# A change to a kernel

A Trainium2 kernel in raw Bass for eight cores. Each change is traced through the code before it is run; then its result is given, and at the end why.

## The inputs

From the reference program:

~~~python
D_MODEL = 1024
BATCH = 1
SEQ = 256
DEPTH = 1
ATTN_HEADS = 8
ATTN_HEAD_DIM = 64
ATTN_W = ATTN_HEADS * ATTN_HEAD_DIM
ROT_DIM = ATTN_HEAD_DIM // 4
ROPE_THETA = 500000.0
MOBA_BLOCK = 256
MOBA_TOPK = 3
MOBA_Q_CHUNK = 32
MLSTM_HEADS = 4
MLSTM_HEAD_DIM = 128
MLSTM_W = MLSTM_HEADS * MLSTM_HEAD_DIM
MLSTM_CHUNK = 64
CONV_WIDTH = 4
PEER_HEADS = 8
PEER_N_KEYS = 128
PEER_N_EXPERTS = PEER_N_KEYS * PEER_N_KEYS
PEER_KEY_DIM = 256
PEER_HALF = PEER_KEY_DIM // 2
PEER_TOPK = 16
PEER_TOKEN_CHUNK = 128
EPS = 1e-6
IN_SPLITS = (ATTN_W, ATTN_W, ATTN_W, MLSTM_W, MLSTM_W, MLSTM_W, MLSTM_W,
             MLSTM_HEADS, MLSTM_HEADS, D_MODEL, D_MODEL)
IN_COLS = sum(IN_SPLITS)
kernel_name = "hybrid_moba_mlstm_peer_block"
_drawn_inputs = setup_inputs
def setup_inputs(seed: int = 0) -> dict:
    key = jax.random.key(seed)
    ks = jax.random.split(key, 24)
    D = D_MODEL
    nrm = lambda k, shape, s: jax.random.normal(k, shape, jnp.float32) * s
    gain = lambda k, shape: 1.0 + 0.02 * jax.random.normal(k, shape, jnp.float32)
    return {
        "x": nrm(ks[0], (BATCH, SEQ, D), 1.0),
        "mix_norm_w": gain(ks[1], (D,)),
        "w_in": nrm(ks[2], (D, IN_COLS), D ** -0.5),
        "q_norm_w": gain(ks[3], (ATTN_HEAD_DIM,)),
        "k_norm_w": gain(ks[4], (ATTN_HEAD_DIM,)),
        "conv_w": nrm(ks[5], (CONV_WIDTH, 2 * MLSTM_W), CONV_WIDTH ** -0.5),
        "conv_b": nrm(ks[6], (2 * MLSTM_W,), 0.01),
        "igate_b": nrm(ks[7], (MLSTM_HEADS,), 0.1),
        "fgate_b": 3.0 + jax.random.uniform(ks[8], (MLSTM_HEADS,), jnp.float32, 0.0, 3.0),
        "mlstm_norm_w": gain(ks[9], (MLSTM_W,)),
        "w_attn_branch": nrm(ks[10], (ATTN_W, D), ATTN_W ** -0.5),
        "w_mlstm_branch": nrm(ks[11], (MLSTM_W, D), MLSTM_W ** -0.5),
        "merge_b": nrm(ks[12], (2, D), 0.01),
        "w_out": nrm(ks[13], (D, D), D ** -0.5),
        "ffn_norm_w": gain(ks[14], (D,)),
        "peer_w_query": nrm(ks[15], (D, PEER_HEADS * PEER_KEY_DIM), D ** -0.5),
        "peer_keys_1": nrm(ks[16], (PEER_HEADS, PEER_N_KEYS, PEER_HALF), PEER_HALF ** -0.5),
        "peer_keys_2": nrm(ks[17], (PEER_HEADS, PEER_N_KEYS, PEER_HALF), PEER_HALF ** -0.5),
        "peer_w_down": nrm(ks[18], (PEER_N_EXPERTS, D), D ** -0.5),
        "peer_w_up": nrm(ks[19], (PEER_N_EXPERTS, D), 0.5),
    }
def setup_inputs(seed=0):
    import zlib
    import numpy as np
    out = dict(_drawn_inputs(seed))
    spreads = {}
    factors = {'q_norm_w': 5.434,
     'k_norm_w': 4.594,
     'conv_b': 3.701,
     'igate_b': 64.0,
     'mlstm_norm_w': 2.921,
     'merge_b': 6.482}
    for name, (base, spread) in spreads.items():
        noise = np.random.default_rng([zlib.crc32(name.encode()), seed]).standard_normal(out[name].shape)
        drawn = base * np.exp(spread * noise) if base else spread * noise
        out[name] = __import__('jax').numpy.asarray(drawn.astype(out[name].dtype))
    for name, factor in factors.items():
        out[name] = (out[name] * factor).astype(out[name].dtype)
    return out
~~~

## The kernel

This version passes the check below. Parts that the changes do not touch are left out, as marked.

~~~python
from contextlib import ExitStack
import numpy as np
import concourse.bass as bass
from concourse import mybir
CORES = 8
T, D = 256, 1024
OWN = T // CORES
FIRST = T - OWN
TT, KD = T // 128, D // 128
AH, AD = 8, 64
MH, MD = 4, 128
PAIRS = AH // 2
ROT = AD // 4
CONV = 4
HALO = 2 * OWN
PH, NK, TOPK = 8, 128, 16
GROUPS, GH = 2, PH // 2
EPS = 1e-6
BIG = 1e30
LOWEST = -3.4028234663852886e38
COL = {}
_at = 0
for _n, _w in (("aq", 512), ("ak", 512), ("av", 512), ("mq", 512), ("mk", 512), ("mv", 512),
               ("mo", 512), ("mi", MH), ("mf", MH), ("ga", D), ("gm", D)):
    COL[_n] = _at
    _at += _w
CHUNKS = [("mk", 0), ("mq", 0), ("mv", 0), ("ak", 0), ("aq", 0), ("av", 0), ("mo", 0), ("ga", 0), ("ga", 1),
          ("gm", 0), ("gm", 1), ("wab", 0), ("wmb", 0), ("wo", 0), ("wo", 1),
          ("wq", 0), ("wq", 1), ("wq", 2), ("wq", 3)]
KV = ("mk", "mv", "ak", "av")
BRANCH = ("wab", "wmb")
INDEX = {_c: _i for _i, _c in enumerate(CHUNKS)}
KV_ORDER = [_c for _c in CHUNKS if _c[0] in KV]
OWN_ORDER = [_c for _c in CHUNKS if _c[0] not in KV]
CE = 4096
UE = CE // 2
UNIT_COLS = UE // KD
BLOCKS = {_n: 2 if _n in BRANCH or _n == "mq" else 1 for _n, _ in OWN_ORDER}
RING = 6
POOL_LO = 704
EXPERT = 2 * D
GRING = RING * CE // EXPERT
GATHERS = GROUPS * TOPK
VEC = {}
_at = 0
for _n, _w in (("mixw", KD), ("ffw", KD), ("cw", CONV * 2 * MH), ("cb", 2 * MH), ("mnw", MH), ("mb", 2 * KD),
               ("qnw", 1), ("knw", 1)):
    VEC[_n] = _at
    _at += _w
NVEC = _at
CON = {}
_at = 0
for _n, _w in (("tri", TT * OWN), ("sel", OWN), ("iota", TOPK)):
    CON[_n] = (_at, _w)
    _at += _w
NCON = _at
LAST = GATHERS - 3
COLS = D // GH
PIECES = [("down", LAST + k, 0, D) for k in range(3)] + [("up", LAST + k, D, D) for k in range(2)]
PIECES += [("col%d" % j, GATHERS - 1, D + COLS * j, COLS) for j in range(GH)]
SPREADS = 3
FILL = {LAST - 3: (512,), LAST - 2: (512, 512), LAST - 1: (512,) * 5, LAST: (256,)}
GF = 32
GHALF = 64
MISC = {_n: _i for _i, _n in enumerate(("r", "krot0", "krot1", "kss", "qss", "qrot", "gb", "S0", "S1", "ST",
                                        "num", "PT", "PV", "hss", "x2ss", "sc0", "sc1"))}
ROOTS = {"r": 2, "kss": 3, "qss": 4, "hss": 5, "x2ss": 6}
def build(nc, a, out):
    f32, f32r, u32 = mybir.dt.float32, mybir.dt.float32r, mybir.dt.uint32
    ALU, ACT, AXX = mybir.AluOpType, mybir.ActivationFunctionType, mybir.AxisListType.X
    keep = ExitStack()
    sems = {}
    def S(name):
        if name not in sems:
            sems[name] = keep.enter_context(nc.semaphore(name))
        return sems[name]
    def sb(name, shape, dt=f32):
        return keep.enter_context(nc.sbuf_tensor(name, shape, dt))
    class Link:
        def __init__(self, eng, name):
            self.eng, self.sem, self.n = eng, S(name), 0
        def mark(self, ins):
            self.n += 1
            ins.then_inc(self.sem, 1)
        def settle(self):
            self.eng.wait_ge(self.sem, self.n)
        def __call__(self, ins):
            self.mark(ins)
            self.settle()
    with keep:
# ... lines 91 to 113 left out
        rcol = sb("rcol", [128, 2 * TT])
        hbuf = sb("hbuf", [128, KD * HALO])
        xown = sb("xown", [128, KD, OWN])
        nat = sb("nat", [128, 2, 2 * 128])
# ... lines 118 to 122 left out
        arow = sb("arow", [128, 4, 2])
        aT = sb("aT", [128, PAIRS, OWN])
        hm = sb("hm", [128, 3, MH * OWN])
        mos = sb("mos", [128, MH * OWN])
        gate = sb("gate", [128, 2 * KD, OWN])
        yT = sb("yT", [128, 2, KD, OWN])
        rb2 = sb("rb2", [128, OWN])
        kv = keep.enter_context(nc.psum_tensor("kv", [128, 4, 512], f32))
        own = keep.enter_context(nc.psum_tensor("own", [128, 2, 512], f32))
        misc = keep.enter_context(nc.psum_tensor("misc", [128, 2, 512], f32))
# ... lines 133 to 148 left out
        result = nat[:].rearrange("p i n -> p (i n)")[:, 0:D // GH]
        acc = kv[:, 0, 0:D // GH]
# ... lines 151 to 158 left out
        pq = va[:, 0, :].rearrange("p (k t) -> p k t", t=OWN)
        cosw, rotw = mkbuf[:, 3 * T:4 * T], hm[:, 0, :]
        pscale = ksq[:, 0:2 * T]
        sel4 = gate[0:MH].rearrange("p k t -> p (k t)").rearrange("p (h n) -> p h n", h=MH)
        con4 = yT[0:MH].rearrange("p i k t -> p i (k t)")
        grow = mkbuf[0:MH, 0:3 * T].rearrange("p (i t) -> p i t", i=3)
        hown = hbuf[:].rearrange("p (k t) -> p k t", k=KD)
        h2 = hbuf[:, 0:KD * OWN].rearrange("p (k t) -> p k t", k=KD)
        x2sq, x2 = yT[:, 1], gate[:, 0:KD, :]
        rI, rLF, rTMP = range(3)
        rG, rNM, rT = rI, rLF, rTMP
# ... lines 170 to 179 left out
        total = vmf[:, 480:482]
        last_rows = vmf[:, 482:482 + len(PIECES)].bitcast(u32)
        spread = vmf[:, 512:512 + SPREADS * OWN].rearrange("p (i t) -> p i t", i=SPREADS)
        def const(name):
            at, w = CON[name]
            return con[:, at:at + w]
        def vcol(name, i=0, n=1):
            return vec[:, VEC[name] + i:VEC[name] + i + n]
        def bank(name):
            return misc[:, MISC[name] % 2, :]
        def own_place(o):
            return kv[:, 1, :] if o % 3 == 2 else own[:, o % 3, :]
        def raw_unit(u):
            n = INDEX[KV_ORDER[u // 2]]
            return ring[:, n % RING, UE * (u % 2):UE * (u % 2) + UE]
        def by_pair(ap):
            return ap.rearrange("p (h t) -> p h t", h=4)
        blk = keep.enter_context(nc.Block())
        @blk.sync
        def _(sp):
            def chunk(n):
                if n >= RING:
                    old = CHUNKS[n - RING]
                    if old[0] in KV:
                        u = 2 * KV_ORDER.index(old) + 2
                        sp.wait_ge(S("lo_dve"), u)
                        sp.wait_ge(S("lo_pool"), u)
                    else:
                        sp.wait_ge(S("own_done"), OWN_ORDER.index(old) + 1)
                for i in range(2):
                    sp.dma_start(ring[:, n % RING, UE * i:UE * i + UE], a["weights"][n, i]).then_inc(
                        S("raw%d_%d" % (n % RING, i)), 16)
            sp.dma_start(pack[:], a["pack"]).then_inc(S("pack_loaded"), 16)
            sp.dma_start(xT[:], a["xT"]).then_inc(S("x_loaded"), 16)
            for n in range(3):
                chunk(n)
            sp.dma_start(gbias[:], a["gbias"]).then_inc(S("gates_loaded"), 16)
            sp.dma_start(con4, a["con4"]).then_inc(S("gates_loaded"), 16)
            sp.dma_start(sel4, a["sel4"]).then_inc(S("gates_loaded"), 16)
            sp.dma_start(smask[0:OWN], a["smask"]).then_inc(S("con_loaded"), 16)
            sp.wait_ge(S("angles_blank"), 2)
            for i in range(2):
                sp.dma_start(angles[AD * i:AD * i + ROT], a["angles"]).then_inc(S("con_loaded"), 16)
            for n in range(3, len(CHUNKS)):
                if CHUNKS[n] == ("wq", 2):
                    sp.wait_ge(S("st_done"), 1)
                    sp.dma_start(mkbuf[:, 0:2 * PH * NK], a["keysT"]).then_inc(S("keys_loaded"), 16)
                chunk(n)
            sp.wait_ge(S("result"), 1)
            sp.dma_start(out[0:64], result[0:64]).then_inc(S("stored0"), 16)
            sp.wait_ge(S("result"), 2)
            sp.dma_start(out[64:128], result[64:128]).then_inc(S("stored1"), 16)
            sp.wait_ge(S("stored0"), 16)
            sp.wait_ge(S("stored1"), 16)
        @blk.gpsimd
        def _(pool):
            P = nc.gpsimd
            link = Link(pool, "pool_link")
            def lo(u):
                pool.wait_ge(S("w_hi"), u + 1)
                if u >= 2:
                    pool.wait_ge(S("unit_done"), u - 1)
                P.tensor_tensor(wlo[:, u % 2, 0:POOL_LO], raw_unit(u)[:, 0:POOL_LO], whi[:, u % 2, 0:POOL_LO].bitcast(f32),
                                ALU.subtract).then_inc(S("lo_pool"), 1)
            P.memset(eps[:], EPS).then_inc(S("eps_ready"), 1)
            P.memset(meanD[:], 1.0 / D).then_inc(S("ones_ready"), 1)
            P.memset(ones[:], 1.0).then_inc(S("ones_ready"), 1)
            P.memset(meanM[:], 1.0 / MD).then_inc(S("ones_ready"), 1)
            for i, blank in enumerate((1.0, 0.0)):
                P.memset(angles[:, i, :], blank).then_inc(S("angles_blank"), 1)
            P.memset(upk[:, :, 0:CONV - 1], 0.0).then_inc(S("pad_ready"), 1)
            lo(0)
            pool.wait_ge(S("x_squared"), 1)
            for n in (4, 2, 1):
                link(P.tensor_tensor(sq[:, 0:n], sq[:, 0:n], sq[:, n:2 * n], ALU.add))
            pool.sem_inc(S("x_sq_summed"), 1)
            lo(1)
            lo(2)
            lo(3)
            lo(4)
            pool.wait_ge(S("k_sigmoid"), 1)
            P.tensor_tensor(cvk, cvk, sgk, ALU.mult).then_inc(S("k_silu"), 1)
            pool.wait_ge(S("q_sigmoid"), 1)
            P.tensor_tensor(cvq[:], cvq[:], sgq[:], ALU.mult).then_inc(S("q_silu"), 1)
            for u in (5, 6, 7):
                lo(u)
            pool.wait_ge(S("rotary_weighted"), 2)
            pool.wait_ge(S("kv_taken"), 6)
            P.tensor_tensor(by_pair(kc), by_pair(kn), cosw.unsqueeze(1).broadcast_to([128, PAIRS, T]),
                            ALU.mult).then_inc(S("k_cos"), 1)
            pool.wait_ge(S("h2_ready"), 2)
            pool.wait_ge(S("r2_ready"), 1)
            r2 = rb2[:].unsqueeze(1).broadcast_to([128, KD, OWN])
            for j in range(GH):
                P.tensor_tensor(h2rep[:, :, j, :], h2, r2, ALU.mult).then_inc(S("h2_repeated"), 1)
            for i in range(GATHERS):
                grp, k = divmod(i, TOPK)
                slot = (i + EXPERT_SLOT0) % GRING
                if i % 8 == 0:
                    pool.wait_ge(S("experts_ready"), i // 8 + 1)
                if i == 0:
                    pool.wait_ge(S("own_done"), len(OWN_ORDER) - 2)
                if i == RING * 2 - 4:
                    pool.wait_ge(S("own_done"), len(OWN_ORDER))
                if i >= GRING:
                    pool.wait_ge(S("up_done"), i - GRING + 1)
                if i < LAST:
                    P.indirect_dma_start(gring[:, slot, :], None, a["experts"],
                                         bass.IndirectOffsetOnAxis(ap=expert[:, grp, k:k + 1], axis=0)).then_inc(S("row%d" % slot), 16)
            for col, (name, i, at, n) in enumerate(PIECES):
                P.indirect_dma_start(gring[:, (i + EXPERT_SLOT0) % GRING, at:at + n], None, a["experts"].rearrange("n (b d) -> (n b) d", d=n),
                                     bass.IndirectOffsetOnAxis(ap=last_rows[:, col:col + 1], axis=0)).then_inc(S("%s_of%d" % (name, i)), 16)
        @blk.scalar
        def _(act):
            A = nc.scalar.activation
            def root(name, dst, src):
                act.wait_ge(S("misc_full"), MISC[name] + 1)
                A(dst, src, ACT.Sqrt, bias=eps[0:dst.shape[0], :]).then_inc(S("root"), 1)
            def hi(u):
                n = INDEX[KV_ORDER[u // 2]]
                act.wait_ge(S("raw%d_%d" % (n % RING, u % 2)), 16 * (n // RING + 1))
                if u >= 2:
                    act.wait_ge(S("unit_done"), u - 1)
                    act.wait_ge(S("lo_dve"), u - 1)
                    act.wait_ge(S("lo_pool"), u - 1)
                A(whi[:, u % 2, :], raw_unit(u), ACT.Copy).then_inc(S("w_hi"), 1)
            def to_turn(name, j=0):
                o = OWN_ORDER.index((name, j))
                act.wait_ge(S("own_done"), o + 1)
                if o >= 2:
                    act.wait_ge(S("turned"), o - 1)
                n = 128 * BLOCKS[name]
                A(nat[:, o % 2, 0:n], own_place(o)[:, 0:n], ACT.Copy).then_inc(S("to_turn"), 1)
            act.wait_ge(S("eps_ready"), 1)
            A(rb2[:, 0:1], eps[:], ACT.Sqrt)
            for k in range(KD):
                act.wait_ge(S("x_weighted"), k + 1)
                A(xhi[:, k, :], xw[:, k, :], ACT.Copy).then_inc(S("x_hi"), 1)
            act.wait_ge(S("raw0_0"), 16)
            for i in range(2):
                half = slice(UE // 2 * i, UE // 2 * i + UE // 2)
                A(whi[:, 0, half], raw_unit(0)[:, half], ACT.Copy).then_inc(S("w_hi0"), 1)
            act.wait_ge(S("w_hi0"), 2)
            act.sem_inc(S("w_hi"), 1)
            act.wait_ge(S("x_loaded"), 16)
            A(scr[:], xTf, ACT.Square).then_inc(S("x_squared"), 1)
            hi(1)
# ... lines 327 to 329 left out
            hi(3)
            to_turn("mq")
            hi(4)
            act.wait_ge(S("k_conv"), 1)
            act.wait_ge(S("r_ready"), 1)
            A(sgk, cvk, ACT.Sigmoid).then_inc(S("k_sigmoid"), 1)
            hi(5)
            act.wait_ge(S("q_conv"), 1)
            A(sgq[:], cvq[:], ACT.Sigmoid).then_inc(S("q_sigmoid"), 1)
            hi(6)
            act.wait_ge(S("gates_read"), 1)
            A(grow[:, rTMP, :], grow[:, rTMP, :], ACT.Exp, scale=-1.0).then_inc(S("f_exp"), 1)
            act.wait_ge(S("f_exp"), 1)
            A(grow[:, rTMP, :], grow[:, rTMP, :], ACT.Ln, bias=1.0).then_inc(S("f_ln"), 1)
            hi(7)
            act.wait_ge(S("kv_taken"), 6)
            act.wait_ge(S("k_silu"), 1)
            A(ksq, kn, ACT.Square).then_inc(S("k_squared"), 1)
            to_turn("aq")
            act.wait_ge(S("own_taken"), OWN_ORDER.index(("aq", 0)) + 1)
            A(qn[:, 1, :], qn[:, 0, :], ACT.Square).then_inc(S("q_squared"), 1)
            act.wait_ge(S("con_loaded"), 48)
            for j in range(1, PAIRS):
                A(smask[OWN * j:OWN * j + OWN], smask[0:OWN], ACT.Copy).then_inc(S("mask_ready"), 1)
            root("kss", pscale, bank("kss"))
            root("qss", qn[:, 2, :], bank("qss")[:, 0:PAIRS * OWN])
            to_turn("mo")
            act.wait_ge(S("decay_sum"), 1)
            A(decay, decay, ACT.Exp).then_inc(S("decay_exp"), 1)
            A(floor, floor, ACT.Exp).then_inc(S("decay_exp"), 1)
            to_turn("ga", 0)
            act.wait_ge(S("s_max"), 1)
            for i in range(2):
                A(p[:, i, :], p[:, i, :], ACT.Exp, bias=arow[:, 1, i:i + 1], scale=AD ** -0.5,
# ... lines 364 to 366 left out
            A(rb2[:, 0:1], eps[:], ACT.Sqrt)
            to_turn("gm", 1)
            root("hss", hm[:, 0, :], bank("hss")[:, 0:MH * OWN])
            act.wait_ge(S("own_taken"), OWN_ORDER.index(("mo", 0)) + 1)
            A(mos[:], mos[:], ACT.Sigmoid).then_inc(S("mo_sigmoid"), 1)
            to_turn("wab")
            for i, name in enumerate(("ga", "gm")):
                act.wait_ge(S("own_taken"), OWN_ORDER.index((name, 1)) + 1)
                gg = gate[:, KD * i:KD * i + KD, :]
                A(gg, gg, ACT.Sigmoid).then_inc(S("gate_sigmoid"), 1)
            A(rb2[:, 0:1], eps[:], ACT.Sqrt)
            to_turn("wmb")
            to_turn("wo", 0)
            to_turn("wo", 1)
            root("x2ss", rb2[:], bank("x2ss")[:, 0:OWN])
            to_turn("wq", 0)
            to_turn("wq", 1)
            act.wait_ge(S("xrep_full"), 1)
            A(xrep, xrp.rearrange("p b n -> p (b n)"), ACT.Copy).then_inc(S("xrep_ready"), 1)
            to_turn("wq", 2)
            to_turn("wq", 3)
            for grp in range(GROUPS):
                act.wait_ge(S("top_ready"), grp + 1)
                A(g[:, grp, :], g[:, grp, :], ACT.Exp, accum_out=total[:, grp:grp + 1]).then_inc(S("g_exp"), 1)
            for i in range(GATHERS):
                act.wait_ge(S("dot"), i + 1)
                A(acted[:, i:i + 1], dots[:, i:i + 1], ACT.Gelu).then_inc(S("gelu"), 1)
        @blk.vector
        def _(dve):
            V = nc.vector
            link = Link(dve, "dve_link")
            def lo(u):
                dve.wait_ge(S("w_hi"), u + 1)
                if u >= 2:
                    dve.wait_ge(S("unit_done"), u - 1)
                V.tensor_tensor(wlo[:, u % 2, POOL_LO:], raw_unit(u)[:, POOL_LO:], whi[:, u % 2, POOL_LO:].bitcast(f32),
                                ALU.subtract).then_inc(S("lo_dve"), 1)
            def full(name):
                dve.wait_ge(S("misc_full"), MISC[name] + 1)
                return bank(name)
            def free(ins):
                ins.then_inc(S("misc_free"), 1)
            def took(ins):
                ins.then_inc(S("own_taken"), 1)
            def own_bank(name, j=0, cols=4 * OWN):
                o = OWN_ORDER.index((name, j))
                dve.wait_ge(S("turned"), o + 1)
                return own_place(o)[:, 256:256 + cols]
            def evac_kv(u):
                dve.wait_ge(S("unit_done"), u + 1)
                src = kv[:, 2 * (u % 2):2 * (u % 2) + 2, 0:T]
                name, half = KV_ORDER[u // 2][0], u % 2
                if name in ("mk", "ak"):
                    dst = upk[:, 2 * half:2 * half + 2, CONV - 1:] if name == "mk" else by_pair(kn)[:, 2 * half:2 * half + 2, :]
                    V.tensor_tensor(dst, src, rb[:].unsqueeze(1).broadcast_to([128, 2, T]), ALU.mult).then_inc(S("kv_taken"), 1)
                else:
                    dst = (vm if name == "mv" else va)[:, :, UNIT_COLS * half:UNIT_COLS * half + UNIT_COLS]
                    link.mark(V.tensor_scalar(dst[:, 0, :], src[:, 0, :], rcol[:, 0:1], None, ALU.mult))
                    V.tensor_scalar(dst[:, 1, :], src[:, 1, :], rcol[:, 2:3], None, ALU.mult).then_inc(S("kv_taken"), 1)
            for i in range(2):
                for j in range(2):
                    V.memset(headmean[AD * i:AD * i + AD, AD * j:AD * j + AD], 1.0 / AD if i == j else 0.0).then_inc(S("headmean_ready"), 1)
            for table in (ident, rot):
                V.memset(table[:], 0.0).then_inc(S("tables_blank"), 1)
# ... lines 431 to 441 left out
            link.mark(V.reciprocal(rcol[:], rcol[:]))
            link(V.reciprocal(rb[:, T - HALO:], rb[:, T - HALO:]))
            V.tensor_tensor(hown, xw[:, :, T - HALO:], rb[:, T - HALO:].unsqueeze(1).broadcast_to([128, KD, HALO]),
                            ALU.mult).then_inc(S("hown_ready"), 1)
            free(V.reciprocal(rb[:, 0:T - HALO], rb[:, 0:T - HALO]))
            dve.wait_ge(S("misc_free"), 1)
            dve.sem_inc(S("r_ready"), 1)
# ... lines 449 to 452 left out
            dve.wait_ge(S("tables_blank"), 2)
            for j in range(GH):
                at = slice(OWN * j, OWN * j + OWN)
                V.tensor_copy(ident[at, at], const("sel")[at]).then_inc(S("ident_ready"), 1)
            dve.wait_ge(S("ident_ready"), GH)
            half = ROT // 2
            ident2, rot2 = (m[:].rearrange("p (i n) -> p i n", i=2) for m in (ident, rot))
            link.mark(V.tensor_scalar(rot2[:, :, 0:half], ident2[:, :, half:ROT], -1.0, None, ALU.mult))
            link(V.tensor_copy(rot2[:, :, half:ROT], ident2[:, :, 0:half]))
            V.tensor_scalar(rotw, rot[:], vcol("knw"), None, ALU.mult).then_inc(S("rotary_weighted"), 1)
            dve.wait_ge(S("pad_ready"), 1)
            dve.wait_ge(S("kv_taken"), 2)
            for tap in range(CONV):
                for h in range(MH):
                    src = upk[:, h, tap:tap + T]
                    w = vcol("cw", 2 * MH * tap + MH + h)
                    if tap == 0:
                        ins = V.tensor_scalar(cvk[:, h, :], src, w, vcol("cb", MH + h), ALU.mult, ALU.add)
                    else:
                        ins = V.scalar_tensor_tensor(out=cvk[:, h, :], in0=src, scalar=w, in1=cvk[:, h, :], op0=ALU.mult, op1=ALU.add)
                    link.mark(ins)
                link.settle()
            dve.sem_inc(S("k_conv"), 1)
            V.tensor_scalar(cosw, angles[:, 0, :], vcol("knw"), None, ALU.mult).then_inc(S("rotary_weighted"), 1)
            lo(4)
            evac_kv(2)
            evac_kv(3)
            src = own_bank("mq", cols=MH * HALO).rearrange("p (i h t) -> p i h t", i=2, h=MH)
            link(V.tensor_copy(upq[:, :, 0:CONV], src[:, 0, :, OWN - CONV:]))
            took(V.tensor_copy(upq[:, :, CONV:], src[:, 1]))
            dve.wait_ge(S("own_taken"), 1)
            wide = [128, MH, OWN]
            for tap in range(CONV):
                src = upq[:, :, tap + 1:tap + 1 + OWN]
                w = vcol("cw", 2 * MH * tap, MH).unsqueeze(2).broadcast_to(wide)
                if tap == 0:
                    link(V.tensor_tensor(cvq[:], src, w, ALU.mult))
                    link(V.tensor_tensor(cvq[:], cvq[:], vcol("cb", 0, MH).unsqueeze(2).broadcast_to(wide), ALU.add))
                else:
                    link(V.tensor_tensor(tq[:], src, w, ALU.mult))
                    link(V.tensor_tensor(cvq[:], cvq[:], tq[:], ALU.add))
            dve.sem_inc(S("q_conv"), 1)
            lo(5)
            dve.wait_ge(S("gates_loaded"), 48)
            dve.wait_ge(S("gates_full"), 1)
            src = own[:, 1, :]
            for r, at in ((rI, 0), (rLF, GF)):
                link.mark(V.tensor_copy(grow[:, r, :], src[at:at + MH, 0:T]))
            link.settle()
            for r, at in ((rI, GHALF), (rLF, GHALF + GF)):
                link.mark(V.tensor_tensor(grow[:, r, :], grow[:, r, :], src[at:at + MH, 0:T], ALU.add))
            link.settle()
            for r in (rI, rLF):
                link.mark(V.tensor_tensor(grow[:, r, :], grow[:, r, :], rb[0:MH, :], ALU.mult))
            link.settle()
# ... lines 508 to 514 left out
            lo(7)
            took(V.tensor_copy(qn[:, 0, :], own_bank("aq")))
            for i in range(2):
                free(V.tensor_tensor(by_pair(kr)[:, 2 * i:2 * i + 2, :], full("krot%d" % i).rearrange("p (h t) -> p h t", h=2),
# ... lines 519 to 551 left out
            V.tensor_tensor(qn[:, 3, :], qn[:, 1, :], qn[:, 2, :], ALU.add).then_inc(S("q_ready"), 1)
            src = full("gb")
            link.mark(V.tensor_copy(gcol[:], src[:, 0:TT * MH].rearrange("p (t h) -> p t h", t=TT)))
            rows = src[:, 8:8 + 2 * MH * OWN].rearrange("p (h i t) -> p i h t", h=MH, i=2)
            link.mark(V.tensor_copy(by_pair(floor), rows[:, 1]))
            for i in range(TT):
# ... lines 558 to 571 left out
            def take_gate(name, j):
                at = (0 if name == "ga" else KD) + 4 * j
                took(V.tensor_tensor(gate[:, at:at + 4, :], by_pair(own_bank(name, j)),
                                     vcol("mb", at, 4).unsqueeze(2).broadcast_to([128, 4, OWN]), ALU.add))
# ... lines 576 to 596 left out
            dve.wait_ge(S("misc_free"), MISC["num"] + 1)
            V.tensor_tensor(hm[:, 2, :], hm[:, 1, :], hm[:, 1, :], ALU.mult).then_inc(S("hm_squared"), 1)
            free(V.tensor_copy(pT.rearrange("p a b q -> p (a b q)"), full("PT")))
            take_gate("gm", 0)
# ... lines 601 to 618 left out
            dve.wait_ge(S("own_taken"), OWN_ORDER.index(("wmb", 0)) + 1)
            V.tensor_tensor(yT[:, 0], yT[:, 0], yT[:, 1], ALU.add).then_inc(S("y_ready"), 1)
            ffw = vcol("ffw", 0, KD).unsqueeze(2).broadcast_to([128, KD, OWN])
            for j in range(2):
                half = slice(4 * j, 4 * j + 4)
                took(V.tensor_tensor(x2[:, half, :], by_pair(own_bank("wo", j)), xown[:, half, :], ALU.add))
                dve.wait_ge(S("own_taken"), OWN_ORDER.index(("wo", j)) + 1)
                V.tensor_tensor(h2[:, half, :], x2[:, half, :], ffw[:, half, :], ALU.mult).then_inc(S("h2_ready"), 1)
            link(V.tensor_tensor(x2sq, x2, x2, ALU.mult))
            V.tensor_reduce(rb2[:], x2sq.rearrange("p k t -> p t k"), AXX, ALU.add).then_inc(S("x2_squared"), 1)
# ... lines 629 to 632 left out
            def take_queries(j):
                took(V.tensor_tensor(pq[:, 4 * j:4 * j + 4, :], by_pair(own_bank("wq", j)),
                                     rb2[:].unsqueeze(1).broadcast_to([128, 4, OWN]), ALU.mult))
            EIGHT = TOPK // 2
            def decode(grp, r, side):
# ... lines 638 to 644 left out
                link(V.tensor_tensor(hits, rank[:, 0, :, eight].unsqueeze(3).broadcast_to(shape),
                                     const("iota")[:, 0:side].unsqueeze(1).unsqueeze(1).broadcast_to(shape), ALU.is_equal))
                link(V.tensor_tensor(hits, hits, rank[:, 1, :, 0:side].unsqueeze(2).broadcast_to(shape), ALU.mult))
                link(V.tensor_reduce(picked[:, :, eight], hits, AXX, ALU.add))
                ins = V.scalar_tensor_tensor(out=expert[:, grp, eight], in0=picked[:, 0, eight], scalar=float(NK), in1=picked[:, 1, eight],
                                             op0=ALU.mult, op1=ALU.add)
                if (grp, r) == (GROUPS - 1, 1):
                    link(ins)
                    for col, (name, i, at, n) in enumerate(PIECES):
                        k = i % TOPK
                        link.mark(V.tensor_scalar(last_rows[:, col:col + 1], expert[:, grp, k:k + 1], (EXPERT // n).bit_length() - 1, at // n,
                                                  ALU.logical_shift_left, ALU.bitwise_or))
                    link.settle()
                    dve.sem_inc(S("experts_ready"), 1)
                else:
                    ins.then_inc(S("experts_ready"), 1)
            def sums(grp, side):
                shape = [128, side, side]
                all_pairs = cand[:, grp, 0:side * side]
                link(V.tensor_tensor(all_pairs.rearrange("p (i j) -> p i j", i=side), val[:, grp, 0, 0:side].unsqueeze(2).broadcast_to(shape),
                                     val[:, grp, 1, 0:side].unsqueeze(1).broadcast_to(shape), ALU.add))
                return all_pairs
            def eight_best(grp, r):
                eight = slice(EIGHT * r, EIGHT * r + EIGHT)
                for b in range(2):
                    link.mark(V.max(val[:, grp, b, eight], score[:, grp, b, :]))
                link.settle()
                for b in range(2):
                    link.mark(V.max_index(key[:, grp, b, eight], val[:, grp, b, eight], score[:, grp, b, :]))
                link.settle()
# ... lines 675 to 692 left out
            def gates(grp):
                dve.wait_ge(S("g_exp"), grp + 1)
                link(V.reciprocal(total[:, grp:grp + 1], total[:, grp:grp + 1]))
                link(V.tensor_scalar(g[:, grp], g[:, grp], total[:, grp:grp + 1], None, ALU.mult))
            take_queries(0)
            take_queries(1)
            choose(0)
            take_queries(2)
            take_queries(3)
            choose(1)
            gates(0)
            gates(1)
            def weigh(i):
                grp, k = divmod(i, TOPK)
                dve.wait_ge(S("gelu"), i + 1)
                if i >= SPREADS:
                    dve.wait_ge(S("up_done"), i - SPREADS + 1)
                V.tensor_scalar(spread[:, i % SPREADS, :], const("sel"), acted[:, i:i + 1], g[:, grp, k:k + 1], ALU.mult, ALU.mult).then_inc(S("spread"), 1)
            dve.wait_ge(S("xrep_ready"), 1)
            for i in range(GATHERS):
                slot = (i + EXPERT_SLOT0) % GRING
                if i < LAST:
                    dve.wait_ge(S("row%d" % slot), 16 * (i // GRING + 1))
                else:
                    dve.wait_ge(S("down_of%d" % i), 16)
                down = gring[:, slot, 0:D]
                V.scalar_tensor_tensor(out=down, in0=down, scalar=1.0, in1=xrep, op0=ALU.mult, op1=ALU.mult,
                                       accum_out=dots[:, i:i + 1]).then_inc(S("dot"), 1)
                weigh(i)
            for half in range(2):
                rows = slice(64 * half, 64 * half + 64)
                dve.wait_ge(S("half_done"), half + 1)
                V.tensor_copy(result[rows], acc[rows]).then_inc(S("result"), 1)
        @blk.tensor
        def _(pe):
            mm = nc.tensor.matmul
            def use(name):
                if MISC[name] >= 2:
                    pe.wait_ge(S("misc_free"), MISC[name] - 1)
                return bank(name)
            def filled(ins):
                ins.then_inc(S("misc_full"), 1)
            def unit_products(u, pairs):
                name = KV_ORDER[u // 2][0]
                parts = {"w": (whi, wlo), "x": (xhi, xlo)}
                for i in range(2):
                    at = slice(128 * i, 128 * i + 128)
                    dst = kv[:, 2 * (u % 2) + i, 0:T]
                    for wl, xl in pairs:
                        w, x = parts["w"][wl][:, u % 2, :].rearrange("p (k n) -> p k n", k=KD), parts["x"][xl]
                        if u == 0 and i == 0 and xl == 1:
                            pe.wait_ge(S("x_lo"), KD)
                        for k in range(KD):
                            if u == 0 and i == 0 and (wl, xl) == (0, 0):
                                pe.wait_ge(S("x_hi"), k + 1)
                                pe.wait_ge(S("w_hi0"), 1 + k // (KD // 2))
                            f = dict(start=k == 0 and (wl, xl) == (0, 0), stop=k == KD - 1 and wl == 1)
                            if name in ("mk", "ak"):
                                last = mm(dst, w[:, k, at], x[:, k, :], **f)
                            else:
                                last = mm(dst, x[:, k, at], w[:, k, :], **f)
                return last
            def unit_high(u):
                if u >= 2:
                    pe.wait_ge(S("kv_taken"), u - 1)
                if u:
                    pe.wait_ge(S("w_hi"), u + 1)
                unit_products(u, ((0, 0), (0, 1)))
            def unit_low(u):
                pe.wait_ge(S("lo_dve"), u + 1)
                pe.wait_ge(S("lo_pool"), u + 1)
                unit_products(u, ((1, 0),)).then_inc(S("unit_done"), 1)
            def unit(u):
                unit_high(u)
                unit_low(u)
            def own_chunk(name, j=0):
                o, n = OWN_ORDER.index((name, j)), INDEX[name, j]
                for i in range(2):
                    pe.wait_ge(S("raw%d_%d" % (n % RING, i)), 16 * (n // RING + 1))
                if o == 2:
                    pe.wait_ge(S("kv_taken"), 7)
                if o >= 3:
                    pe.wait_ge(S("own_taken"), o - 2)
                slices = 4 if name in BRANCH else KD
                w = ring[:, n % RING, :].rearrange("p (k b j c) -> p k j b c", k=slices, j=GH, c=128)
                for k in range(slices):
                    if name == "wab":
                        acts = [aT[:, k, :]]
                    elif name == "wmb":
                        acts = [hm[:, 1, OWN * k:OWN * k + OWN]]
                    elif name == "wo":
                        acts = [yT[:, 0, k, :]]
                    elif name == "wq":
                        acts = [h2[:, k, :]]
                    elif name == "mq":
                        acts = [hown[:, k, 0:OWN], hown[:, k, OWN:]]
                    else:
                        acts = [hown[:, k, OWN:]]
                    for i, x in enumerate(acts):
                        at = slice(128 * i, 128 * i + 128 * w.shape[3])
                        for t in range(GH):
                            last = mm(own_place(o)[OWN * t:OWN * t + OWN, at], x, w[:, k, t], start=k == 0 and i == 0, stop=k == slices - 1 and i == len(acts) - 1)
                last.then_inc(S("own_done"), 1)
            def turn(name, j=0):
                o = OWN_ORDER.index((name, j))
                pe.wait_ge(S("to_turn"), o + 1)
                for b in range(BLOCKS[name]):
                    last = nc.tensor.transpose(own_place(o)[:, 256 + 128 * b:384 + 128 * b], nat[:, o % 2, 128 * b:128 * b + 128], ident[:])
                last.then_inc(S("turned"), 1)
            pe.wait_ge(S("pack_loaded"), 16)
            dst = own[:, 1, :]
            for k in range(KD // 2):
                for half in range(2):
                    pe.wait_ge(S("x_weighted"), k + 1 + KD // 2 * half)
                    for i, at in enumerate((GHALF * half, GHALF * half + GF)):
                        kk = k + KD // 2 * half
                        last = mm(dst[at:at + MH, 0:T], gw[:, kk, MH * i:MH * i + MH], xw[:, kk, :], start=k == 0, stop=k == KD // 2 - 1)
            last.then_inc(S("gates_full"), 1)
            unit_high(0)
            unit_low(0)
            unit_high(1)
            pe.wait_ge(S("ones_ready"), 3)
            pe.wait_ge(S("x_sq_summed"), 1)
            dst = use("r")
            mm(dst[:, 0:T], meanD[:], sq[:, 0, :], start=True, stop=True)
            for i in range(TT):
                last = mm(dst[:, T + 2 * i:T + 2 * i + 2], sq[:, 0, 128 * i:128 * i + 128], meanD[:, 0:2], start=True, stop=True)
            filled(last)
            unit_low(1)
            pe.wait_ge(S("hown_ready"), 1)
            own_chunk("mq")
            unit(2)
            pe.wait_ge(S("ident_ready"), GH)
            turn("mq")
            for u in (3, 4, 5):
                unit(u)
# ... lines 829 to 832 left out
            for i in range(2):
                filled(mm(use("krot%d" % i), rotw, kn[:, 512 * i:512 * i + 512], start=True, stop=True))
            turn("aq")
            unit(6)
# ... lines 837 to 839 left out
            for i in range(2):
                head = headmean[:, AD * i:AD * i + OWN]
                for j in range(PAIRS):
                    last = mm(dst[OWN * j:OWN * j + OWN, T * i:T * i + T], head, ksq[:, T * j:T * j + T], start=True, stop=True)
            filled(last)
            pe.wait_ge(S("q_squared"), 1)
            filled(mm(use("qss")[:, 0:PAIRS * OWN], headmean[:], qn[:, 1, :], start=True, stop=True))
            unit(7)
            own_chunk("mo")
            pe.wait_ge(S("q_normed"), 1)
            filled(mm(use("qrot")[:, 0:PAIRS * OWN], rot[:], qn[:, 0, :], start=True, stop=True))
            pe.wait_ge(S("gate_rows"), 1)
            dst = use("gb")
            for i in range(TT):
                mm(dst[:, MH * i:MH * i + MH], grow[:, rG, 128 * i:128 * i + 128], ident[0:MH, 0:MH], start=True, stop=True)
            for h in range(MH):
                last = mm(dst[:, 8 + 2 * OWN * h:8 + 2 * OWN * (h + 1)].rearrange("p (i t) -> p i t", i=2), sel4[:, h, :],
                          grow[:, rNM:rT + 1, FIRST:], start=True, stop=True)
            filled(last)
# ... lines 859 to 862 left out
            for i in range(2):
                dst = use("S%d" % i)
                rows = slice(AD * i, AD * i + AD)
                for j in range(PAIRS):
                    last = mm(dst[OWN * j:OWN * j + OWN, 0:T], qn[rows, 3, OWN * j:OWN * j + OWN], kT[rows, T * j:T * j + T], start=True, stop=True)
                filled(last)
            own_chunk("ga", 1)
# ... lines 870 to 922 left out
            def scores(grp):
                pe.wait_ge(S("keys_loaded"), 16)
                pe.wait_ge(S("own_taken"), OWN_ORDER.index(("wq", 2 * grp + 1)) + 1)
                dst = use("sc%d" % grp)
                for b in range(2):
                    for j in range(GH):
                        h = GH * grp + j
                        last = mm(dst[OWN * j:OWN * j + OWN, NK * b:NK * b + NK], pq[:, 2 * h + b, :], keysT[:, b, h, :], start=True, stop=True)
                filled(last)
# ... lines 932 to 941 left out
            scores(0)
            pe.wait_ge(S("h2_repeated"), GH)
            for k in range(KD):
                last = mm(xrp[:, k // 4, 128 * (k % 4):128 * (k % 4) + 128], h2rep[:, k].rearrange("p r t -> p (r t)"), ident[:],
# ... lines 946 to 953 left out
            for i in range(GATHERS):
# ... lines 955 to 960 left out
                for j in range(GH):
# ... lines 962 to 965 left out
                    if i == GATHERS - 1 and j % 2:
                        last.then_inc(S("half_done"), 1)
                if i < GATHERS - 1:
                    last.then_inc(S("up_done"), 1)
# ... lines 970 to 972 left out
def shape_constants(core):
# ... lines 974 to 981 left out
    con = {
        "tri": mask.T.reshape(TT, 128, OWN).transpose(1, 0, 2).reshape(128, TT * OWN),
        "sel": np.tile(np.eye(OWN, dtype=np.float32), (GH, 1)),
        "iota": np.tile(np.arange(TOPK, dtype=np.float32), (128, 1)),
# ... lines 986 to 992 left out
def kernel(**inputs):
# ... lines 994 to 996 left out
    def columns(name, j):
        if name in KV or name in ("mq", "aq", "mo", "ga", "gm"):
            at = COL[name] + 512 * j
            return a["w_in"][:, at:at + 512]
        if name in BRANCH:
            return a["w_attn_branch" if name == "wab" else "w_mlstm_branch"]
        return a["w_out" if name == "wo" else "peer_w_query"][:, 512 * j:512 * j + 512]
    def chunk(name, j):
        w = columns(name, j)
        w = w.reshape(-1, 128, w.shape[1]).transpose(1, 0, 2)
        if name in KV:
            w = w.reshape(128, KD, 2, UNIT_COLS).transpose(0, 2, 1, 3)
        return w.reshape(128, 2, UE).transpose(1, 0, 2)
    def rows(v):
        return v.reshape(-1, 128).T
    gw = a["w_in"][:, COL["mi"]:COL["mi"] + 2 * MH].reshape(KD, 128, 2 * MH).transpose(1, 0, 2).reshape(128, 2 * MH * KD)
    vec = {"mixw": rows(a["mix_norm_w"]), "ffw": rows(a["ffn_norm_w"]), "cw": rows(a["conv_w"].reshape(-1)), "cb": rows(a["conv_b"]),
           "mnw": rows(a["mlstm_norm_w"]), "mb": rows(a["merge_b"].reshape(-1)),
           "qnw": np.tile(a["q_norm_w"], 2)[:, None], "knw": np.tile(a["k_norm_w"], 2)[:, None]}
# ... lines 1016 to 1030 left out
    aps = {n: nc.dram_tensor("in_" + n, v.shape, mybir.dt.from_np(v.dtype), kind="ExternalInput").ap() for n, v in maps[0].items()}
    out = nc.dram_tensor("out", (GH * OWN, D // GH), mybir.dt.float32, kind="ExternalOutput").ap()
# ... lines 1033 to 1037 left out
~~~

## The check

Each version is built for the chip and then run in the instruction-level simulator with its race detector on. The run must end, and the outputs must be finite and agree with the reference within bounds. A version can fail by a data race, a semaphore race, a deadlock, NaN or inf, wrong values, a read of memory that it has not written, or a refusal by the build. The simulator fills memory that was never written with NaN and refuses most reads of bytes that still belong to an earlier tile. The race detector takes semaphore waits and drains, with what follows from them, as order. Queue order serves between TensorE's matmuls and transposes, except in the row-tile case below; on another engine it does not order a compute instruction's write after an earlier compute instruction's read, whatever the distance. It also counts as data races, when nothing orders them, two engines on one PSUM bank and 32-partition quadrant, reads included; two matmuls from different row tiles of one tiling mode into one bank and quadrant; and two Pool instructions in which different Q7 cores both read or both write the same 16 partitions, the cores being counted from each operand's start partition. A wait on an engine's compute instruction covers its earlier compute instructions. Most reads of SBUF or PSUM bytes last written under another tensor's name are refused, padding included.

## Change 1, to the kernel above

~~~diff
--- before.py
+++ after.py
@@ -59,7 +59,7 @@
 PIECES = [("down", LAST + k, 0, D) for k in range(3)] + [("up", LAST + k, D, D) for k in range(2)]
 PIECES += [("col%d" % j, GATHERS - 1, D + COLS * j, COLS) for j in range(GH)]
 SPREADS = 3
-FILL = {LAST - 3: (512,), LAST - 2: (512, 512), LAST - 1: (512,) * 5, LAST: (256,)}
+FILL = {LAST - 3: (512,), LAST - 2: (512, 512), LAST - 1: (512,) * 5}
 GF = 32
 GHALF = 64
 MISC = {_n: _i for _i, _n in enumerate(("r", "krot0", "krot1", "kss", "qss", "qrot", "gb", "S0", "S1", "ST",
@@ -225,9 +225,9 @@
                     sp.wait_ge(S("st_done"), 1)
                     sp.dma_start(mkbuf[:, 0:2 * PH * NK], a["keysT"]).then_inc(S("keys_loaded"), 16)
                 chunk(n)
-            sp.wait_ge(S("result"), 1)
+            sp.wait_ge(S("result0"), 1)
             sp.dma_start(out[0:64], result[0:64]).then_inc(S("stored0"), 16)
-            sp.wait_ge(S("result"), 2)
+            sp.wait_ge(S("result1"), 1)
             sp.dma_start(out[64:128], result[64:128]).then_inc(S("stored1"), 16)
             sp.wait_ge(S("stored0"), 16)
             sp.wait_ge(S("stored1"), 16)
@@ -391,6 +391,8 @@
             for i in range(GATHERS):
                 act.wait_ge(S("dot"), i + 1)
                 A(acted[:, i:i + 1], dots[:, i:i + 1], ACT.Gelu).then_inc(S("gelu"), 1)
+            act.wait_ge(S("half_done"), 1)
+            A(result[0:64], acc[0:64], ACT.Copy).then_inc(S("result0"), 1)
         @blk.vector
         def _(dve):
             V = nc.vector
@@ -477,7 +479,7 @@
             lo(4)
             evac_kv(2)
             evac_kv(3)
-            src = own_bank("mq", cols=MH * HALO).rearrange("p (i h t) -> p i h t", i=2, h=MH)
+            src = own_bank("mq", cols=MH * HALO).rearrange("p (h i t) -> p i h t", i=2, h=MH)
             link(V.tensor_copy(upq[:, :, 0:CONV], src[:, 0, :, OWN - CONV:]))
             took(V.tensor_copy(upq[:, :, CONV:], src[:, 1]))
             dve.wait_ge(S("own_taken"), 1)
@@ -719,10 +721,8 @@
                 V.scalar_tensor_tensor(out=down, in0=down, scalar=1.0, in1=xrep, op0=ALU.mult, op1=ALU.mult,
                                        accum_out=dots[:, i:i + 1]).then_inc(S("dot"), 1)
                 weigh(i)
-            for half in range(2):
-                rows = slice(64 * half, 64 * half + 64)
-                dve.wait_ge(S("half_done"), half + 1)
-                V.tensor_copy(result[rows], acc[rows]).then_inc(S("result"), 1)
+            dve.wait_ge(S("half_done"), 2)
+            V.tensor_copy(result[64:128], acc[64:128]).then_inc(S("result1"), 1)
         @blk.tensor
         def _(pe):
             mm = nc.tensor.matmul
@@ -777,21 +777,21 @@
                 w = ring[:, n % RING, :].rearrange("p (k b j c) -> p k j b c", k=slices, j=GH, c=128)
                 for k in range(slices):
                     if name == "wab":
-                        acts = [aT[:, k, :]]
+                        x = aT[:, k, :]
                     elif name == "wmb":
-                        acts = [hm[:, 1, OWN * k:OWN * k + OWN]]
+                        x = hm[:, 1, OWN * k:OWN * k + OWN]
                     elif name == "wo":
-                        acts = [yT[:, 0, k, :]]
+                        x = yT[:, 0, k, :]
                     elif name == "wq":
-                        acts = [h2[:, k, :]]
+                        x = h2[:, k, :]
                     elif name == "mq":
-                        acts = [hown[:, k, 0:OWN], hown[:, k, OWN:]]
+                        x = hown[:, k, :]
                     else:
-                        acts = [hown[:, k, OWN:]]
-                    for i, x in enumerate(acts):
-                        at = slice(128 * i, 128 * i + 128 * w.shape[3])
-                        for t in range(GH):
-                            last = mm(own_place(o)[OWN * t:OWN * t + OWN, at], x, w[:, k, t], start=k == 0 and i == 0, stop=k == slices - 1 and i == len(acts) - 1)
+                        x = hown[:, k, OWN:]
+                    rows, groups = (HALO, GH // 2) if name == "mq" else (OWN, GH)
+                    for t in range(GH):
+                        u, at = t % groups, 128 * (t // groups)
+                        last = mm(own_place(o)[rows * u:rows * u + rows, at:at + 128 * w.shape[3]], x, w[:, k, t], start=k == 0 and t < groups, stop=k == slices - 1 and t >= GH - groups)
                 last.then_inc(S("own_done"), 1)
             def turn(name, j=0):
                 o = OWN_ORDER.index((name, j))
~~~

### Trace

1. The hunks, in order.
- `FILL` loses its `LAST: (256,)` entry; its use is in the tensor engine's last loop (lines left out).
- Sync: waits on `result` 1 and 2 become `result0` >= 1 and `result1` >= 1; these gate the two output DMAs.
- Scalar: after the Gelu loop, a wait `half_done` >= 1 and a Copy `acc[0:64]` (PSUM kv bank 0) to `result[0:64]` (SBUF `nat`), incrementing `result0`.
- Vector: the `mq` view changes from `(i h t)` to `(h i t)`.
- Vector: the two-half result loop becomes one copy of rows 64:128 after `half_done` >= 2.
- Tensor: `own_chunk` is rewritten; `mq` uses a 64-column stationary `hown[:, k, :]` and two row groups of 64; the other names keep 32-row groups.

2. `FILL`. Readers of `FILL` lie in the left-out lines 970 to 972. The keys `LAST - 3`, `LAST - 2`, `LAST - 1` remain, and LAST = 29. The names suggest filler matmuls of the given widths. Could the reader index `FILL[i]` for i = 29? The passing dictionary has no key for 0..25, 30 or 31, while the loop runs over all GATHERS = 32, so a lookup by i must tolerate absent keys. Whether a filler also carries the opening of some bank is unseen; nothing printed depends on it.

3. Sync waits. `result0` has one increment, by scalar; `result1` has one, by vector. Each is waited for at 1. No other printed line names `result`, so the pair is complete.

4. Scalar copy. `half_done` is incremented at i = 31 when `j % 2` is true: j = 1 and j = 3. `acc = kv[:, 0, 0:256]`. At j = 1 rows 0:64 are complete; columns of `acc` for j go to rows 32j..32j+31, matching the old vector copy of rows 0:64 after `half_done` >= 1. Scalar reads quadrants 0 and 1 of bank 0. Concurrent users: PE writing j = 2, 3 into quadrants 2 and 3 (as before, when vector read rows 0:64 during j = 2, 3), and vector reading rows 64:128, quadrants 2 and 3, after `half_done` >= 2. Collisions are per bank and quadrant, as the Trainium skill's PSUM page states, so scalar on 0,1 and vector on 2,3 do not meet.

5. Could a filler or a later matmul write quadrants 0,1 of bank 0 after j = 1? Fillers keyed 26 to 28 precede i = 31 in the PE queue, and matmuls complete in order. `half_done` at j = 1 of i = 31 therefore covers them. The vector copy formerly had the same exposure at the same count.

6. `result` is `nat`, [128, 2, 256] viewed as [128, 512], columns 0:256. So `result[0:64]` is `nat[0:64, 0, :]`. Earlier users: scalar `to_turn` writes `nat[:, o % 2, 0:n]`, PE transposes read it. Scalar now writes after `half_done`, a PE increment later than all PE transposes, so read before write is ordered. The write-after-write with scalar's own `to_turn("wq", ...)`: PE waited for `to_turn`, then turned, then incremented `half_done`; scalar's wait covers that chain. For vector, `half_done` carries the same chain through PE. Scalar and vector write disjoint partitions.

7. Operands: ACT.Copy from fp32 PSUM to fp32 SBUF, start partition 0, 64 rows: legal. Vector: start partition 64, 64 rows: legal. Does the Gelu loop leave scalar late? Scalar waits `dot` up to 32, which vector increments before `weigh(31)`, so no circular wait: vector's `weigh` waits `gelu`, scalar's copy follows Gelu 31, PE follows `spread`.

8. The Copy function: the Gelu set is active; the Trainium skill's ScalarE page lists copy as filler in every set. No wrong table.

9. `own_chunk` for `mq`. `n` = 1, `slices` = 8, ring row 4096 = (k 8)(b 1)(j 4)(c 128); `b` comes from `4096/(8*4*128)` = 1. After the rearrange `p k j b c`, `w[:, k, t]` is [128, 1, 128], and `w.shape` is (128, 8, 4, 1, 128), `w.shape[3]` = 1. For BRANCH names, slices 4, b = 2, `w.shape[3]` = 2, so at spans 256 columns.

10. Non-`mq` names: rows = 32, groups = 4. For t in 0..3, `u` = t, `t // 4` = 0, `at` = 0. Output `[32t:32t+32, 0:128*b]`. start: k == 0 and t < 4, always true at k = 0. stop: k == last and t >= 0, true. That equals the old lines with one act, i = 0.

11. `mq`: rows = 64, groups = 2. t = 0: u 0, at 0, rows 0:64, cols 0:128, start at k = 0. t = 1: u 1, rows 64:128, cols 0:128, start. t = 2: u 0, at 128, rows 0:64, cols 128:256, no start. t = 3: u 1, rows 64:128, cols 128:256, no start. x = `hown[:, k, :]`, [128, 64] as stationary, M = 64, output 64 rows. Output start partitions 0 and 64 are legal for a 64-column tile.

12. Accumulation bits. At k = 0, t = 0 the `start` clears the whole bank on quadrants 0,1; t = 1 on quadrants 2,3. t = 2 then writes cols 128:256 without start: bits are clear, so it overwrites and sets. k >= 1 adds everywhere. The bits of cols 0:128 stay set because no later start touches the bank. Right by the PSUM page's rule.

13. stop: k = 7 and t >= 2. For t = 0 and t = 1 at k = 7 stop is false, so columns 0:128 never get a stop of their own. On hardware `last_mm` has no effect. The passing code had the same pattern: stop only for i = 1 (columns 128:256), columns 0:128 of i = 0 never stopped, and start only for i = 0. So the simulator accepts a bank closed by the later columns; the check reads scalar only after `own_done`, attached to the last matmul.

14. Layout in `own_place(0)`: with M = 64, output row 64u + r is token r of the HALO 64 tokens (r = i*32 + tt); column 128*(t // 2) + c is channel c of block t, t = 2*cb + u. So row = 64u + 32i + tt, column = 128*cb + c, head h = t = 2cb + u.

15. `to_turn("mq")`: BLOCKS 2, n = 256, copies `own_place(0)[:, 0:256]` to `nat[:, 0, 0:256]`. `turn` transposes each block b into columns 256+128b..: partition c, column 128b + row = 128b + 64u + 32i + tt. That is 64*(2b + u) + 32i + tt = 64h + 32i + tt: order (h i t).

16. The new vector view is `"p (h i t) -> p i h t"` with i = 2, h = 4, t = 32, cols = MH * HALO = 256. `src[:, 0, :, OWN - CONV:]` is i = 0, last four tokens of the halo; `src[:, 1]` is own tokens. It matches step 15. Old order: columns 128i + 32t + tt, i.e. (i h t), matched the old view. Consistent.

17. The meaning of i: `hown` covers the last HALO = 64 tokens; old acts used `[0:OWN]` for i = 0 and `[OWN:]` for i = 1. Same.

18. Shape of the stationary: `hown[:, k, :]` has step 1, 64 elements, in `hbuf`, fully written by `hown_ready`'s instruction. Waited for by `pe.wait_ge(S("hown_ready"), 1)` before `own_chunk("mq")`.

19. Row tiles: contraction is 128 partitions for all of these, so one row tile; column tiles of 64 at 0 and 64 touch disjoint quadrants. Two column tiles may share a bank at the same time. Same-tile writes follow queue order. PE against other engines on own bank 0: o = 0, no earlier reader. The gates use own bank 1, untouched by o = 0.

20. The name `rows` inside `own_chunk` is local, and `u` shadows nothing used there; `at` is fresh. `last` holds t = 3 at k = last, completing last, so `own_done` covers all.

21. Vector tail: `dve.wait_ge(S("half_done"), 2)` with no earlier vector wait on 1: the count is 2 in the end. Scalar's wait at 1 on `half_done` and vector's at 2 are both met by one engine's ordered increments, so no semaphore race.

22. Removing the `LAST` filler: does it remove an ordering? A filler sits on PE; no printed wait names it. Timing only, as far as the printed lines show.

23. Weighing. No fault found. The riskiest access is the regrouped `mq` accumulation into the own bank and its reordered read, closed by `"p (h i t) -> p i h t"` matching column 64h + 32i + tt. The second is scalar's write of `result[0:64]`, closed by `act.wait_ge(S("half_done"), 1)`. The forecast is a pass; the residual risk is the unseen reader of `FILL`.

Verdict before the run: it passes the check (chance of passing: 88 in 100).

### Result

The version passed the check. It also gave the right result on a Trainium2 chip.

## Why change 1 passed

A near version failed with a data race:

~~~text
PsumBankConflict: PSUM bank conflict (core 0): Activation READ(kv) and the earlier DVE READ(kv) both use PSUM bank 0, partitions 64-95, and nothing orders them: the earlier instruction is DVE instruction #301 and engine Activation is only synchronized with DVE instructions through #299.
Prior Instruction I-1128 : DVE TensorCopy wait:S[half_done]>=2 out=[dt.float32@nat_set+32768:[[512, 64], [1, 144]]] in=[dt.float32@kv_set+131072:[[2048, 64], [1, 144]]]  update:S[result1]++1
[cut]
~~~

From that version to this one:

~~~diff
--- before.py
+++ after.py
@@ -60,6 +60,5 @@
 PIECES += [("col%d" % j, GATHERS - 1, D + COLS * j, COLS) for j in range(GH)]
 SPREADS = 3
-FILL = {LAST - 3: (512,), LAST - 2: (512, 512), LAST - 1: (512,) * 5, LAST: (256,)}
-SHARE = 144
+FILL = {LAST - 3: (512,), LAST - 2: (512, 512), LAST - 1: (512,) * 5}
 GF = 32
 GHALF = 64
@@ -229,5 +228,5 @@
             sp.wait_ge(S("result0"), 1)
             sp.dma_start(out[0:64], result[0:64]).then_inc(S("stored0"), 16)
-            sp.wait_ge(S("result1"), 2)
+            sp.wait_ge(S("result1"), 1)
             sp.dma_start(out[64:128], result[64:128]).then_inc(S("stored1"), 16)
             sp.wait_ge(S("stored0"), 16)
@@ -393,6 +392,6 @@
                 act.wait_ge(S("dot"), i + 1)
                 A(acted[:, i:i + 1], dots[:, i:i + 1], ACT.Gelu).then_inc(S("gelu"), 1)
-            act.wait_ge(S("half_done"), 2)
-            A(result[64:128, SHARE:], acc[64:128, SHARE:], ACT.Copy).then_inc(S("result1"), 1)
+            act.wait_ge(S("half_done"), 1)
+            A(result[0:64], acc[0:64], ACT.Copy).then_inc(S("result0"), 1)
         @blk.vector
         def _(dve):
@@ -723,8 +722,6 @@
                                        accum_out=dots[:, i:i + 1]).then_inc(S("dot"), 1)
                 weigh(i)
-            dve.wait_ge(S("half_done"), 1)
-            V.tensor_copy(result[0:64], acc[0:64]).then_inc(S("result0"), 1)
             dve.wait_ge(S("half_done"), 2)
-            V.tensor_copy(result[64:128, 0:SHARE], acc[64:128, 0:SHARE]).then_inc(S("result1"), 1)
+            V.tensor_copy(result[64:128], acc[64:128]).then_inc(S("result1"), 1)
         @blk.tensor
         def _(pe):
~~~

The change could most easily have broken in kv bank 0, where two engines now drain `acc`. The rule, from the PSUM skill page and repeated by the message, is that two engines must not touch one bank and 32-partition quadrant unordered, reads included. Here scalar reads `acc[0:64]` (quadrants 0 and 1) and vector reads `acc[64:128]` (quadrants 2 and 3), so no quadrant is shared, though nothing orders the two reads.

The near version shows the edge. There vector copied `acc[64:128, 0:SHARE]` and scalar copied `acc[64:128, SHARE:]`, both after `half_done` >= 2. Disjoint columns did not help: the message names Activation and DVE reads of bank 0, partitions 64-95, unordered. Splitting by rows at 64 removes that.

The other risk, the regrouped `mq` product, holds because output row 64u + 32i + tt and column block t // 2 turn into column 64h + 32i + tt, which `"p (h i t) -> p i h t"` reads. In the bank, `start=k == 0 and t < groups` clears each pair of quadrants once; t = 2 and 3 then overwrite clear bits at k = 0 and add afterwards.

The trace in hindsight. The forecast was right. Step 4 decided it, with steps 12 and 14 to 16 for `mq`. Step 5 is true as meant: it speaks of quadrants 0 and 1, and the old vector copy of rows 0:64 also waited for `half_done` >= 1. Step 13 is true of the stops: in the passing code too, columns 0:128 (i = 0) never got a stop of their own, and columns 128:256 (i = 1) got it on all 128 rows; now t = 2 and 3 give it to the same columns and rows. Steps 2, 5 and 22 rest on the left-out `FILL` reader and last loop; the run settles that the missing key is tolerated. The pass settles the doubt on `stop`, and the chip gave the right result.

To carry over. When the evacuation of one PSUM bank is split between scalar and vector and nothing orders the two, check that the split falls on 32-partition quadrants, since disjoint columns of one quadrant still conflict, reads included. When a matmul's row grouping changes, follow one index through the transpose to the reader's view.
